# A change to a kernel

A Trainium2 kernel in Tile. Each change is traced through the code before it is run; then its result is given, and at the end why.

## The inputs

From the reference program:

~~~python
D_MODEL = 1024
BATCH = 1
SEQ = 1024
DEPTH = 2
DEC_BATCH = 8
DEC_SEQ = 16
PAST_LEN = 2048
CHUNK = 64
Q_BLOCK = 128
N_MIX_LAYERS = (DEPTH + 1) // 2
N_POOL_LAYERS = DEPTH // 2
A_DK = 128
A_DV = 128
A_HEADS = (D_MODEL // 2) // A_DV
A_W = A_HEADS * A_DK
B_DQK = 64
B_DV = 2 * B_DQK
B_HEADS = (D_MODEL // 2) // B_DV
B_W = B_HEADS * B_DV
IN_COLS = 4 * A_W + 3 * B_W
MIX_W = A_HEADS * A_DV + B_W
POOL_WINDOWS = (2, 4, 8, 16)
POOL_GROUP = D_MODEL // len(POOL_WINDOWS)
POOL_HIST = max(POOL_WINDOWS) - 1
D_FF = 256 * math.ceil(8 * D_MODEL / 3 / 256)
CONV_W = 3
NUM_BUCKETS = 32
MAX_DISTANCE = 128
DN_ALPHA = (2 * DEPTH) ** 0.25
DN_BETA = (8 * DEPTH) ** -0.25
LN_EPS = 1e-5
RMS_EPS = 1e-6
kernel_name = "hgrn2_diffattn_pool_convffn_stream"
_drawn_inputs = setup_inputs
def setup_inputs(seed: int = 0) -> dict:
    key = jax.random.key(seed)
    ks = jax.random.split(key, 24)
    nrm = lambda k, shape, s: jax.random.normal(k, shape, jnp.float32) * s
    return {
        "x_prompt": nrm(ks[0], (BATCH, SEQ, D_MODEL), 1.0),
        "x_sample": nrm(ks[1], (DEC_BATCH, DEC_SEQ, D_MODEL), 1.0),
        "cache_k": nrm(ks[2], (N_MIX_LAYERS, DEC_BATCH, PAST_LEN, B_HEADS, 2 * B_DQK), 1.0),
        "cache_v": nrm(ks[3], (N_MIX_LAYERS, DEC_BATCH, PAST_LEN, B_HEADS, B_DV), 1.0),
        "state_hgrn": nrm(ks[4], (N_MIX_LAYERS, DEC_BATCH, A_HEADS, A_DK, A_DV), 0.5),
        "state_pool": nrm(ks[5], (N_POOL_LAYERS, DEC_BATCH, POOL_HIST, D_MODEL), 1.0),
        "state_ffn_conv": nrm(ks[6], (DEPTH, DEC_BATCH, CONV_W - 1, D_FF), 1.0),
        "w_in_ab": nrm(ks[7], (N_MIX_LAYERS, D_MODEL, IN_COLS), D_MODEL ** -0.5),
        "w_out_ab": nrm(ks[8], (N_MIX_LAYERS, MIX_W, D_MODEL), DN_BETA * MIX_W ** -0.5),
        "lb_logits": nrm(ks[9], (N_MIX_LAYERS, A_W), 0.5),
        "hgrn_norm_g": 1.0 + nrm(ks[10], (N_MIX_LAYERS, A_W), 0.02),
        "diff_lambda": nrm(ks[11], (N_MIX_LAYERS, 4, B_DQK), 0.1),
        "diff_norm_g": 1.0 + nrm(ks[12], (N_MIX_LAYERS, B_DV), 0.02),
        "rel_bias": nrm(ks[13], (NUM_BUCKETS, B_HEADS), 0.2),
        "pool_w": nrm(ks[14], (N_POOL_LAYERS, len(POOL_WINDOWS), POOL_GROUP, POOL_GROUP), DN_BETA * POOL_GROUP ** -0.5),
        "pool_scale": 1.0 + nrm(ks[15], (N_POOL_LAYERS, D_MODEL), 0.02),
        "ffn_w_up": nrm(ks[16], (DEPTH, D_MODEL, 2 * D_FF), D_MODEL ** -0.5),
        "ffn_conv_w": nrm(ks[17], (DEPTH, CONV_W, D_FF), CONV_W ** -0.5),
        "ffn_conv_b": nrm(ks[18], (DEPTH, D_FF), 0.01),
        "ffn_w_down": nrm(ks[19], (DEPTH, D_FF, D_MODEL), DN_BETA * D_FF ** -0.5),
        "ln1_g": 1.0 + nrm(ks[20], (DEPTH, D_MODEL), 0.02),
        "ln1_b": nrm(ks[21], (DEPTH, D_MODEL), 0.01),
        "ln2_g": 1.0 + nrm(ks[22], (DEPTH, D_MODEL), 0.02),
        "ln2_b": nrm(ks[23], (DEPTH, D_MODEL), 0.01),
    }
def setup_inputs(seed=0):
    import zlib
    import numpy as np
    out = dict(_drawn_inputs(seed))
    spreads = {}
    factors = {'hgrn_norm_g': 8.0,
     'diff_norm_g': 8.0,
     'pool_scale': 8.0,
     'ffn_conv_b': 8.0,
     'ln1_b': 3.829,
     'ln2_b': 4.102}
    for name, (base, spread) in spreads.items():
        noise = np.random.default_rng([zlib.crc32(name.encode()), seed]).standard_normal(out[name].shape)
        drawn = base * np.exp(spread * noise) if base else spread * noise
        out[name] = __import__('jax').numpy.asarray(drawn.astype(out[name].dtype))
    for name, factor in factors.items():
        out[name] = (out[name] * factor).astype(out[name].dtype)
    return out
~~~

## The kernel

This version passes the check below. Parts that the changes do not touch are left out, as marked.

~~~python
import math
from contextlib import ExitStack
import numpy as np
import concourse.bass as bass
import concourse.tile as tile
from concourse import mybir
from concourse._compat import with_exitstack
F32 = mybir.dt.float32
F32R = mybir.dt.float32r
BF16 = mybir.dt.bfloat16
U8 = mybir.dt.uint8
AF = mybir.ActivationFunctionType
# ... lines 13 to 16 left out
D = 1024
SEQ = 1024
NS = 8
TS = 16
NTOK = SEQ + NS * TS
NT = NTOK // 128
NPT = SEQ // 128
KD = D // 128
FF = 2816
NF = FF // 128
PAST = 2048
H = 4
DQ = 64
ALPHA = 4.0 ** 0.25
LAM_INIT = 0.8 - 0.6 * math.exp(0.0)
LN_EPS = 1e-5
RMS_EPS = 1e-6
WINDOWS = (2, 4, 8, 16)
HIST = 15
NEG = -1e30
CHUNKS = ((0, 384), (384, 384), (768, 384))
# ... lines 38 to 43 stand in the diff
R1, R2, S3, R3, S4, R4, R5 = 1.523, 1.7, 5, 1.924, 6, 0.553, 1.669
def rel_bucket(rel):
    base = np.where(rel > 0, 16, 0)
    n = np.abs(rel)
    nf = np.maximum(n, 1).astype(np.float32)
    large = 8 + (np.log(nf / np.float32(8)) / np.float32(math.log(16.0)) * np.float32(8)).astype(np.int32)
    large = np.minimum(large, 15)
    return base + np.where(n < 8, n, large)
def shape_constants():
    c = {}
    c["ident"] = np.eye(128, dtype=np.float32)
# ... lines 55 to 89 left out
        same = s // 16 == t // 16
# ... lines 91 to 98 left out
def hybrid_stream_kernel(ctx: ExitStack, tc: tile.TileContext, i, o, k):
# ... lines 100 to 105 left out
    dr = ctx.enter_context(tc.tile_pool(name="dr", bufs=1, space=DRAM))
    wp = pool_of(ctx, "w", 4)
# ... lines 108 to 115 left out
    def x_parts(stack):
        xp = pool_of(stack, "xp", 1, side="right")
        return [xp.tile([128, KD, NTOK], F32R, name=n) for n in ("xh", "xl")]
    x1_s = ctx.enter_context(ExitStack())
    xh, xl = x_parts(x1_s)
    def bank(shape, name):
        return ps.tile(shape, F32, tag="b", name=name)
    def mm(out, a, b, start, stop):
        nc.tensor.matmul(out, a, b, start=start, stop=stop, skip_group_check=True)
    def mm3(out, ah, al, bh, bl, first, last):
        mm(out, ah, bh, first, False)
        mm(out, ah, bl, False, False)
        mm(out, al, bh, False, last)
    def tr(out, in_, n=128):
        nc.tensor.matmul(out, in_, ident[:n, :n], is_transpose=True)
    def split(hi, lo, src, sub=None):
        nc.scalar.copy(hi, src)
        (sub or nc.vector).tensor_tensor(lo, src, hi, ALU.subtract)
    def raw_tile(name="raw"):
        return wp.tile([128, 1024], F32, tag="raw", name=name, bufs=3)
    def split_half(src, sub=None):
        hi = wp.tile([128, 512], F32R, tag="wh", name="hi", bufs=8)
        lo = wp.tile([128, 512], F32R, tag="wl", name="lo", bufs=8)
        split(hi, lo, src, sub or nc.gpsimd)
        return hi, lo
    def load_blocks(src, n, sub=None):
        raw = raw_tile()
        nc.sync.dma_start(raw.rearrange("p (a b) -> p a b", a=src.shape[1]), src)
        return split_blocks(raw, n, sub)
    def split_blocks(raw, n, sub=None):
        hs, ls = [], []
        w = 1024 // n
        for c in range(2):
            hi, lo = split_half(raw[:, 512 * c:512 * c + 512], sub)
            hs += [hi[:, a:a + w] for a in range(0, 512, w)]
            ls += [lo[:, a:a + w] for a in range(0, 512, w)]
        return hs, ls
    def load_cols(w, c0, sub=None):
        hs, ls = [], []
        for q in range(2):
            h, lo = load_blocks(w[:, 4 * q:4 * q + 4, c0:c0 + 256], 4, sub)
            hs += h
            ls += lo
# ... lines 159 to 161 left out
    def load_up(l, c0, sub=None):
        return load_blocks(up_cols(l, c0), 8, sub)
    def load_dn(l, f):
        return load_blocks(i["ffn_w_down"][l, f * 128:(f + 1) * 128, :].unsqueeze(1), 2)
    def to_xt(src, t0):
        for j in range(0, KD, 4):
            p = bank([128, 4, 128], "pxt")
            for q in range(4):
                tr(p[:, q, :], src[:, (j + q) * 128:(j + q + 1) * 128])
            split(xh[:, j:j + 4, t0:t0 + 128], xl[:, j:j + 4, t0:t0 + 128], p)
# ... lines 172 to 175 left out
    def rms_scale(ss, n):
        nc.scalar.activation(ss, ss, AF.Sqrt, scale=1.0 / n, bias=eps[:ss.shape[0], 1:2])
# ... lines 178 to 194 left out
    def store_rows():
        while rows_due:
            nc.sync.dma_start(*rows_due.pop(0))
    def ln_apply():
        while ln_due:
            ln_due.pop(0)()
    def layer_norm_last(lnp, acc_t, sums, g_bc, b_bc, out):
        st = lnp.tile([128, 4], F32, tag="lnst", name="st", bufs=3)
        xg = raw_tile("xg")
# ... lines 204 to 208 left out
        for j in range(2):
            cs = slice(512 * j, 512 * j + 512)
            nc.vector.scalar_tensor_tensor(acc_t[:, cs], xg[:, cs], st[:, 2:3], b_bc[:, cs], ALU.mult, ALU.add)
            nc.sync.dma_start(out[:, cs], acc_t[:, cs])
    def add_res(acc_t, cs, p, sum_col, alpha=ALPHA):
        nc.vector.scalar_tensor_tensor(acc_t[:, cs], acc_t[:, cs], alpha, p, ALU.mult, ALU.add, accum_out=sum_col)
    def bcast(pool, src, tag, name, bufs=1):
        t = pool.tile([128, D], F32, tag=tag, name=name, bufs=bufs)
        nc.sync.dma_start(t, src.partition_broadcast(128))
        return t
    def drain(g):
        for _ in g:
            pass
    def chain(*gens):
        for g in gens:
            yield from g
    def weave(main, side, per_step, skip=0):
        due = 0.0
        for n, _ in enumerate(main):
            if n >= skip:
                due += per_step
            while due >= 1.0:
                due -= 1.0
                next(side, None)
    fm_scr = dr.tile([NT, 128, 3, H, 128], F32, name="fm_scr")
# ... lines 234 to 239 left out
    t4_scr = [dr.tile([4, 2, 128, NTOK // 2], F32, name=f"t4_scr{l}") for l in range(2)]
# ... lines 241 to 243 left out
    def tm_unit(w, t, out):
        a = t * 128
        for kk in range(KD):
            mm3(out, xh[:, kk, a:a + 128], xl[:, kk, a:a + 128], w[0][kk], w[1][kk], kk == 0, kk == KD - 1)
            if kk == 3:
                yield
    def tm_group(st, name, c0, j, along=None, sub=None):
        w = load_cols(w_in, c0 + 256 * j, sub)
        cs = slice(256 * j, 256 * j + 256)
        for t0 in range(0, NT, 3):
            sg = st.tile([128, 3, 256], F32, tag="sg", name="sg")
            for tt in range(3):
                p = bank([128, 256], "ptm")
                for _ in tm_unit(w, t0 + tt, p):
# ... lines 258 to 265 left out
            if name == "ag":
                nc.scalar.activation(sg, sg, AF.Silu)
                nc.gpsimd.tensor_tensor(sg, sg, ga[:, cs].unsqueeze(1).to_broadcast([128, 3, 256]), ALU.mult)
            nc.sync.dma_start(
                tm_scr[name][j][t0 * 128:(t0 + 3) * 128, :].rearrange("(t p) c -> p t c", p=128), sg)
            if name in ("bk", "bv"):
                op, os_ = (o["k_p"], o["k_s"]) if name == "bk" else (o["v_p"], o["v_s"])
                m = min(3, NPT - t0)
                nc.sync.dma_start(
                    op[0, 0].rearrange("(t p) h c -> p t (h c)", p=128)[:, t0:t0 + m, cs], sg[:, 0:m, :])
                if m < 3:
                    nc.sync.dma_start(os_[0].rearrange("b q h c -> (b q) (h c)")[:, cs], sg[:, 2, :])
# ... lines 278 to 290 left out
    def fm_group(st, c0, which):
        wh, wl = load_cols(w_in, c0)
        for j in range(2):
            h = (c0 % 512) // 128 + j
            c = slice(j * 128, j * 128 + 128)
            z = st.tile([128, NTOK], F32, tag="fs", name="z", bufs=1)
            for (a, n) in CHUNKS:
                p = bank([128, n], "pfm")
                for kk in range(KD):
                    mm3(p, wh[kk][:, c], wl[kk][:, c], xh[:, kk, a:a + n], xl[:, kk, a:a + n],
                        kk == 0, kk == KD - 1)
                    if kk in (2, 5):
# ... lines 303 to 321 left out
    def setup_table(sa):
# ... lines 323 to 326 left out
        pt = bank([H, 384], "pt")
# ... lines 328 to 331 left out
    def setup_bias_loads(sa, pa):
# ... lines 333 to 336 left out
        for h in range(H):
            src = t_scr[h:h + 1, 0:256]
            nc.scalar.dma_start(hk[:, h, :], bass.AP(src.tensor, src.offset, [[1, 128], [1, 256]]))
            src = t_scr[h:h + 1, 112:272]
            for c in range(2):
                r0 = 32 * h + 16 * c
                nc.scalar.dma_start(hs[r0:r0 + 16, :], bass.AP(src.tensor, src.offset, [[1, 16], [1, 144]]))
        return flips, hk, hs
    def setup_bias(bias, flips, hk, hs):
        for h in range(H):
            pb = bank([128, 256], "pb")
# ... lines 348 to 350 left out
        pb = bank([128, 144], "pb")
        mm(pb, flips[:, 1, :], hs, True, True)
        nc.vector.tensor_copy(sbias, pb)
    def setup_lambda(ac):
        r = raw_tile("lam")
# ... lines 356 to 365 left out
        pl = bank([128, 1], "pl")
# ... lines 367 to 373 left out
    def setup_conv(l):
        r = raw_tile("r")
        for q, c0 in enumerate(range(0, FF, 1024)):
            n = min(1024, FF - c0)
            a, cs = 32 * q, slice(c0, c0 + n)
            nc.scalar.dma_start(r[a:a + 16, 0:n], i["state_ffn_conv"][l].rearrange("b j f -> (b j) f")[:, cs])
            nc.scalar.dma_start(r[a + 16:a + 19, 0:n], i["ffn_conv_w"][l][:, cs])
            nc.scalar.dma_start(r[a + 19:a + 20, 0:n], i["ffn_conv_b"][l:l + 1, cs])
        yield
        for q, c0 in enumerate(range(0, FF, 1024)):
            a, m = 32 * q, min(8, (FF - c0) // 128)
            pp = bank([128, m, 20], "pp")
# ... lines 386 to 390 left out
    def heads_prompt(sa, pa, bias, nlam, gb):
        head = {}
        live = {}
        def dup(n, h, g):
            assert (n, h // 2) in done
            dst = pa.tile([128, 4, 2, 2, DQ], F32, tag="dup", name="dup", bufs=2)
            hcs = slice((h % 2) * 128, (h % 2) * 128 + 128)
            src = tm_scr[n][h // 2][g * 512:(g + 1) * 512, hcs].rearrange("(t p) (c d) -> p t c d", p=128, c=2)
            for r in range(2):
                for c in range(2):
                    nc.sync.dma_start(dst[:, :, c, r, :], src[:, :, c, :])
            return dst
        def prep(h, g):
            if g == 0:
                hcs = slice((h % 2) * 128, (h % 2) * 128 + 128)
# ... lines 406 to 413 left out
            _, kh, kl, qs, _, _ = head[h]
            cols = slice(g * 512, (g + 1) * 512)
            kdup = dup("bk", h, g)
            qdup = dup("bq", h, g)
            for c in range(2):
                p = bank([128, 4, 128], "pkt")
                for t in range(4):
                    tr(p[:, t, :], kdup[:, t, c].rearrange("p r d -> p (r d)"))
                split(kh[:, c, cols], kl[:, c, cols], p.rearrange("p t c -> p (t c)"))
                p = bank([128, 4, 128], "pqt")
# ... lines 424 to 430 left out
        def scores(h, t):
            _, kh, kl, qs, _, _ = head[h]
            n = (t + 1) * 128
            parts = [(c0, min(512, n - c0)) for c0 in range(0, n, 512)]
            lsum = sa.tile([128, 2, 2], F32, tag="lsum", name="lsum")
            pr = []
            for c in range(2):
# ... lines 438 to 440 left out
                for j, (c0, w) in enumerate(parts):
                    s = bank([128, w], "s")
# ... lines 443 to 451 left out
                if len(parts) == 2:
# ... lines 453 to 455 left out
                for j, (c0, w) in enumerate(parts):
# ... lines 457 to 460 left out
            if len(parts) == 2:
# ... lines 462 to 467 left out
            A = pr[0]
            nc.vector.scalar_tensor_tensor(A[:, 0:n], pr[1][:, 0:n], f, A[:, 0:n], ALU.mult, ALU.add)
            live[h, t] = [A, rl]
        def transposes(h, t):
            A = live[h, t][0]
            ats = []
            for s0 in range(0, t + 1, 4):
                m = min(4, t + 1 - s0)
                p = bank([128, 4, 128], "pat")
                for j in range(m):
                    tr(p[:, j, :], A[:, (s0 + j) * 128:(s0 + j + 1) * 128])
                at = sa.tile([128, 4, 128], F32, tag="at", name="at", bufs=4)
# ... lines 480 to 482 left out
        def values(h, t):
            vt, _, _, _, ob, ssb = head[h]
            _, rl, ats = live.pop((h, t))
            po = bank([128, 128], "po")
# ... lines 487 to 676 left out
    def load_first_block():
        parts = [raw_tile("fm0").rearrange("p (w h t) -> p w h t", w=2, h=H) for _ in range(2)]
# ... lines 679 to 681 left out
    def hgrn(hg, hc, fm0, v0, before_last):
        masks = hc.tile([128, 8, 128], U8, name="masks")
        mraw = raw_tile()
# ... lines 685 to 691 left out
        def begin(bi):
            if bi == NPT:
                fm, v = fm0, v0
            else:
                fm = hg.tile([128, 3, H, 128], F32, tag="fm", name="fm", bufs=3)
                v = hg.tile([128, H, 128], F32, tag="v", name="v", bufs=3)
                load_block(bi, fm, v)
                fm = [fm[:, w] for w in range(3)]
            sf = hg.tile([128, H, 128], F32, tag="sf", name="sf", bufs=3)
            sc = hg.tile([128, H, 128], F32, tag="sc", name="sc", bufs=3)
            nc.gpsimd.memset(sc, 0.0)
            blk[bi] = dict(q=fm[0], P=fm[1], k=fm[2], v=v, sf=sf, sc=sc)
        def level_prep(bi, mi):
            B = blk[bi]
            q, P, kf, sf = B["q"], B["P"], B["k"], B["sf"]
# ... lines 707 to 725 left out
            B["qk", mi] = qk
        def put(bi, mi):
            B = blk[bi]
            mask = masks[:, mi:mi + 1, :].to_broadcast([128, H, 128])
            if mi == 7:
                p = bank([128, H, 128], "psc")
                for h in range(H):
                    mm(p[:, h, :], B["k"][:, h, :], B["q"][:, h, :], True, True)
                nc.vector.copy_predicated(B["sc"], mask, p)
                return
            m = LEVELS[mi]
            def second(x):
                return x.rearrange("p h (b two j) -> p h b two j", two=2, j=m)[:, :, :, 1, :]
            qk = B["qk", mi]
            p = bank([128, H, 64], "psc")
            if m < 32:
                for h in range(H):
                    mm(p[:, h, :].rearrange("p (b j) -> p b j", j=m), qk[:, h, :], second(qk)[:, h], True, True)
                nc.vector.copy_predicated(second(B["sc"]), second(mask), p.rearrange("p h (b j) -> p h b j", j=m))
            else:
                for b in range(64 // m):
                    r = slice(2 * m * b, 2 * m * b + m)
                    for h in range(H):
                        mm(p[r, h, m * b:m * b + m], qk[:, h, r], qk[:, h, 2 * m * b + m:2 * m * b + 2 * m], True, True)
                for b in range(64 // m):
                    r = slice(2 * m * b, 2 * m * b + m)
                    nc.scalar.copy(B["sc"][r, :, 2 * m * b + m:2 * m * b + 2 * m], p[r, :, m * b:m * b + m])
        def edge_prep(bi):
            B = blk[bi]
            qb = hg.tile([128, H, 128], F32, tag="qb", name="qb")
            kb = hg.tile([128, H, 128], F32, tag="kb", name="kb")
            nc.scalar.activation(qb, B["P"], AF.Exp)
            nc.scalar.activation(kb, B["sf"], AF.Exp)
# ... lines 759 to 763 left out
            nc.vector.tensor_tensor(kb, kb, B["k"], ALU.mult)
            nc.vector.tensor_tensor(qb, qb, B["q"], ALU.mult)
            B.update(qb=qb, kb=kb, fl=fl)
        def edge_tr(bi):
            B = blk[bi]
            pk = bank([128, H, 128], "pk")
            for h in range(H):
                tr(pk[:, h, :], B["kb"][:, h, :])
            kt = hg.tile([128, H, 128], F32, tag="kt", name="kt")
            nc.scalar.copy(kt, pk)
            B["kt"] = kt
# ... lines 775 to 780 left out
        def outputs(bi):
            B = blk.pop(bi)
            po = bank([128, H, 128], "po")
            for h in range(H):
                mm(po[:, h, :], B["sc"][:, h, :], B["v"][:, h, :], True, False)
                mm(po[:, h, :], B["qb"][:, h, :], S[:, h, :], False, True)
            pS = bank([128, H, 128], "pS")
            for h in range(H):
                mm(pS[:, h, :], B["kt"][:, h, :], B["v"][:, h, :], True, True)
            for h in range(H):
                nc.vector.scalar_tensor_tensor(S[:, h, :], S[:, h, :], B["fl"][:, h, 0:1], pS[:, h, :],
# ... lines 792 to 795 left out
        def outputs_streams(bi):
            B = blk.pop(bi)
            po = bank([128, H, 128], "po")
            for h in range(H):
                mm(po[:, h, :], B["sc"][:, h, :], B["v"][:, h, :], True, False)
                qe = hg.tile([128, 2, 4, 2, 16], F32, tag="qe", name="qe")
                nc.gpsimd.memset(qe, 0.0)
                qv = B["qb"][:, h, :].rearrange("p (j two q) -> p j two q", two=2, q=16)
                nc.vector.tensor_copy(qe[:, 0, :, 0, :], qv[:, :, 0, :])
                nc.vector.tensor_copy(qe[:, 1, :, 1, :], qv[:, :, 1, :])
                for half in range(2):
# ... lines 807 to 816 left out
                    (nc.gpsimd if half else nc.vector).tensor_tensor(vb, B["v"][:, h:h + 1, :].to_broadcast([128, 4, 128]),
                                            vmask[:, b0:b0 + 4].unsqueeze(2).to_broadcast([128, 4, 128]), ALU.mult)
                    pS = bank([128, 4, 128], "pS")
                    mm(pS, B["kt"][:, h, :], vb, True, True)
                    for b in range(4):
                        nc.vector.scalar_tensor_tensor(s0[:, b, :], s0[:, b, :], B["fl"][:, h, b0 + b:b0 + b + 1],
# ... lines 823 to 830 left out
        for n in range(len(work) + LAG + 1):
            if n < len(work):
                bi, w = work[n]
                if w == 0:
                    begin(bi)
# ... lines 836 to 856 left out
    st = pool_of(x1_s, "st_tm", 3, side="right")
# ... lines 858 to 863 left out
    ssa = per.tile([128, NT, H], F32, name="ssa")
    with ExitStack() as pr_s:
        pa = pool_of(pr_s, "pa", 1)
        sa = pool_of(pr_s, "sa", 2)
        bias = pa.tile([128, H, 256], F32, name="bias")
        setup = {}
        def bring_x(t):
# ... lines 871 to 874 left out
            to_xt(xt, t * 128)
        def first_steps(t):
            if t + 1 < NT:
# ... lines 878 to 888 left out
        def second_steps(t):
            if t == 2:
                setup_bias(bias, *setup["bias"])
            if t in (4, 6):
                setup[t] = setup_conv((t - 4) // 2)
                next(setup[t])
            if t in (6, 8):
                next(setup[t - 2])
        bring_x(0)
        drain(chain(tm_group(st, "bq", 2048, 0, first_steps, nc.vector), tm_group(st, "bk", 2560, 0, second_steps),
                    tm_group(st, "bv", 3072, 0)))
        nlam, coef = setup["lam"]
        side = heads_prompt(sa, pa, bias, nlam, gb)
        weave(chain(tm_group(st, "bq", 2048, 1), tm_group(st, "bk", 2560, 1), tm_group(st, "bv", 3072, 1)),
              side, R1)
        weave(chain(tm_group(st, "ai", 1024, 0), tm_group(st, "ai", 1024, 1), tm_group(st, "ag", 1536, 0)),
              side, R2)
        new = load_new()
        drain(side)
# ... lines 908 to 911 left out
    next(running)
    with ExitStack() as fm_s:
        stf = pool_of(fm_s, "st_fm", 1)
        weave(chain(fm_group(stf, 0, "q"), fm_group(stf, 512, "f"), fm_group(stf, 256, "q"),
# ... lines 916 to 930 left out
    def early_heads():
        w0.extend(load_cols(w_out, 0, nc.vector))
        gates = raw_tile("gates").rearrange("p (t h c) -> p t h c", t=2, h=H)
        for t in range(2):
            ot = raw_tile("ot").rearrange("p (h c) -> p h c", h=8)
            load_heads(t, ot)
            early[t] = ot, gate(t, gates[:, t])
    with ExitStack() as hg_s:
        hc = pool_of(hg_s, "hc", 1, side="right")
        hg = pool_of(hg_s, "hg", 2, side="right")
        for _ in range(S4):
            next(running)
        weave(hgrn(hg, hc, *first_block, early_heads), running, R4)
    more_act.clear()
    xh, xl = x_parts(ctx)
    cst = pool_of(ctx, "cst", 1, side="right").tile([128, NF, 18], F32, name="cst")
    acc_s = []
    def open_acc():
        acc_s.append(ExitStack())
        accp = pool_of(acc_s[0], "accp", 1)
        return [accp.tile([128, D], F32, name=f"acc{t}") for t in range(NT)]
    def load_acc(tiles, rows):
        for t in range(NT):
            nc.sync.dma_start(tiles[t], rows(t))
    def close_acc():
        acc_s.pop().close()
    def scr_rows(l, t):
        return x_scr[l][t * 128:(t + 1) * 128, :]
    with ExitStack() as ph:
        so = pool_of(ph, "so", 2, side="right")
        rms_scale(ssa.rearrange("p t h -> p (t h)"), 128)
        def fetch(t):
            if t not in early:
                ot = so.tile([128, 8, 128], F32, tag="ot", name="ot", bufs=3)
                load_heads(t, ot)
                early[t] = ot, gate(t, so.tile([128, H, 128], F32, tag="gate", name="gt"))
        def heads_norm(t):
            ot, gt = early.pop(t)
# ... lines 969 to 972 left out
        y0 = [raw_tile("y0").rearrange("p (t c) -> p t c", c=256) for _ in range(2)]
        w1 = []
        def first_columns():
            ots = {}
            for t in range(NPT + 3):
                if t == 4:
                    w1.append(load_cols(w_out, 256))
                if t < NPT:
                    fetch(t)
# ... lines 982 to 984 left out
                if 2 <= t < NPT + 2:
                    to_xt(ots.pop(t - 2), (t - 2) * 128)
                    yield
                if t >= 3:
                    p = bank([128, 256], "po")
                    for _ in tm_unit(w0, t - 3, p):
# ... lines 991 to 995 left out
        drain(running)
        at_s.close()
        acc = open_acc()
        load_acc(acc, x_rows)
        sp = pool_of(ph, "sp", 2, side="right")
        sums = sp.tile([128, NT, 4], F32, name="sums", bufs=1)
        def out_unit(w, t, j):
            p = bank([128, 256], "po")
            drain(tm_unit(w, t, p))
            add_res(acc[t], slice(256 * j, 256 * j + 256), p, sums[:, t, j:j + 1])
# ... lines 1006 to 1009 left out
        for t in range(NT):
            if t == 4:
                to_xt(last_ot, NPT * 128)
# ... lines 1013 to 1016 left out
            if t < NPT:
                add_res(acc[t], slice(0, 256), y0[t // 4][:, t % 4, :], sums[:, t, 0:1])
        w3 = load_cols(w_out, 768)
        g_bc = bcast(sp, i["ln1_g"][0], "g", "g_bc")
        b_bc = bcast(sp, i["ln1_b"][0], "bb", "b_bc")
        for t in range(3):
            out_unit(w2, t, 2)
        for t in range(NT):
            if t + 3 < NT:
                out_unit(w2, t + 3, 2)
            if t + 3 == NT - 1:
                first = [load_up(0, 0, nc.vector), load_up(0, FF, nc.vector)]
            ln_apply()
# ... lines 1030 to 1037 stand in the diff
             ("s1", "t1", 0, False), ("b1", "t4", 1, False), ("s4", "x11", 0, False))
    AHEAD = 5
    def ffn_up(l, acc, late, first, leave):
        ua_s = ExitStack()
        ua = pool_of(ua_s, "ua", 2, side="right")
        open_f = {}
        def begin(f):
            ext = ua.tile([128, 2 + SEQ + NS * 18], F32, tag="ext", name="ext")
            bb = ua.tile([128, NTOK], F32, tag="bb", name="bb")
            exs = ext[:, 2 + SEQ:].rearrange("p (b q) -> p b q", q=18)
            nc.vector.memset(ext[:, 0:2], 0.0)
            nc.vector.tensor_copy(exs[:, :, 0:2], prm[l][:, f, 0:16].rearrange("p (b j) -> p b j", j=2))
            open_f[f] = ext, exs, bb
            return ext, exs, bb
        def put_a(f, a, p, n):
            ext, exs, _ = open_f[f]
            m = max(0, min(n, SEQ - a))
            nc.scalar.copy(ext[:, 2 + a:2 + a + m], p[:, 0:m])
            if m < n:
                nc.scalar.copy(exs[:, :, 2:18], p[:, m:n].rearrange("p (b q) -> p b q", q=16))
        def conv(f):
            ext, exs, bb = open_f.pop(f)
            cw = [prm[l][:, f, 16 + j:17 + j] for j in range(4)]
            cv = ua.tile([128, NTOK], F32, tag="cv", name="cv", bufs=1)
            parts = [(cv[:, 0:SEQ], [ext[:, j:j + SEQ] for j in range(3)]),
                     (cv[:, SEQ:].rearrange("p (b q) -> p b q", q=16), [exs[:, :, j:j + 16] for j in range(3)])]
            for dst, tap in parts:
                nc.scalar.activation(dst, tap[0], AF.Identity, scale=cw[0], bias=cw[3])
            for dst, tap in parts:
                for j in (1, 2):
                    nc.vector.scalar_tensor_tensor(dst, tap[j], cw[j], dst, ALU.mult, ALU.add)
            yield
            nc.scalar.activation(cv, cv, AF.Silu)
            nc.gpsimd.tensor_copy(cst[:, f, 0:2], ext[:, SEQ:SEQ + 2])
            nc.gpsimd.tensor_copy(cst[:, f, 2:18].rearrange("p (b j) -> p b j", j=2), exs[:, :, 16:18])
            nc.vector.tensor_tensor(cv, cv, bb, ALU.mult)
# ... lines 1074 to 1105 stand in the diff
        tmp_s = ExitStack()
        tmp = pool_of(tmp_s, "tmp", 1)
        tt = {n: [tp.tile([128, 4, HALF], F32R, name=f"{n}{hl}") for hl in "hl"] for n in ("t1", "t2", "t3")}
        h0, h1 = slice(0, HALF), slice(HALF, NTOK)
        def temp(n):
            return tmp.tile([128, HALF], F32, tag=n, name=n)
        def combine(kk):
            A, B, C = temp("sa"), temp("sb"), temp("sc")
            nc.vector.tensor_tensor(A, xh[:, kk, h0], xl[:, kk, h0], ALU.add)
            nc.gpsimd.tensor_tensor(B, xh[:, kk, h1], xl[:, kk, h1], ALU.add)
            nc.gpsimd.tensor_tensor(C, xh[:, 4 + kk, h1], xl[:, 4 + kk, h1], ALU.add)
            nc.vector.tensor_tensor(A, B, A, ALU.subtract)
            nc.vector.tensor_tensor(B, C, B, ALU.subtract)
            nc.vector.tensor_tensor(C, C, A, ALU.subtract)
            yield
            for n, src in (("t3", B), ("t1", A), ("t2", C)):
                split(tt[n][0][:, kk], tt[n][1][:, kk], src)
            yield
            A, B = temp("sa"), temp("sb")
            nc.gpsimd.tensor_tensor(A, xh[:, 4 + kk, h0], xl[:, 4 + kk, h0], ALU.add)
            nc.vector.tensor_tensor(B, A, C, ALU.subtract)
            parts = [raw_tile("t4") for _ in range(2)]
            split(*[r[:, 0:HALF].bitcast(F32R) for r in parts], B)
            yield
            for n in range(2):
                nc.sync.dma_start(t4_scr[l][kk, n], parts[n][:, 0:HALF])
        def swap():
            for n, x in enumerate((xh, xl)):
                nc.sync.dma_start(x[:, 0:4, h1].bitcast(F32), t4_scr[l][:, n].rearrange("k p t -> p k t"))
        def tokens(n, q, c):
            cs = slice(c * (HALF // 2), (c + 1) * (HALF // 2))
            if n[0] == "t" and n != "t4":
                return [x[:, q, cs] for x in tt[n]]
            k0, side = {"x00": (0, 0), "x10": (4, 0), "x11": (4, 1), "t4": (0, 1)}[n]
            a = side * HALF + cs.start
            return [x[:, k0 + q, a:a + HALF // 2] for x in (xh, xl)]
        raws, wts = {}, {}
        def fetch(f, part):
            raw = raw_tile()
            nc.sync.dma_start(raw.rearrange("p (k c) -> p k c", c=128), up_cols(l, part * FF + f * 128))
            raws[f, part] = raw
        sums = {}
        def prepare(n):
            f, m = PLAIN + n // 7, n % 7
            if f >= NF:
                return
            name = SEVEN[m][0]
            a, b = raws[f, 0], raws[f, 1]
            up, lo = slice(0, 512), slice(512, 1024)
            if m == 1:
                sums[1] = temp("sa")[:, 0:512]
                sums[2] = temp("sb")[:, 0:512]
                nc.vector.tensor_tensor(sums[1], b[:, up], b[:, lo], ALU.add)
                nc.vector.tensor_tensor(sums[2], sums[1], a[:, up], ALU.subtract)
                nc.vector.tensor_tensor(b[:, up], a[:, up], b[:, up], ALU.subtract)
            if name == "s4":
                nc.vector.tensor_tensor(a[:, lo], a[:, lo], sums[2], ALU.subtract)
# ... lines 1163 to 1192 stand in the diff
        side = conv(PLAIN - 1)
        H2 = HALF // 2
        for n in range(n_last + 1):
            f, m = PLAIN + n // 7, n % 7
# ... lines 1197 to 1202 stand in the diff
                fetch(f + 2, 0)
            _, tok, bi, starts = SEVEN[m]
            ext, _, bb = open_f[f]
            wh, wl = wts.pop(n)
            for c in range(2):
                if starts:
                    banks[bi, c] = bank([128, H2], "pu")
                p = banks[bi, c]
                for q in range(4):
                    th, tl = tokens(tok, q, c)
                    mm3(p, wh[:, q], wl[:, q], th, tl, starts and q == 0, q == 3)
                a0, a1 = c * H2, HALF + c * H2
                e0, b0, b1 = ext[:, 2 + a0:2 + a0 + H2], bb[:, a0:a0 + H2], bb[:, a1:a1 + H2]
# ... lines 1216 to 1227 left out
                else:
                    put_a(f, a1, p, H2)
# ... lines 1230 to 1233 left out
            if m in (0, 1, 2, 3, 4):
                next(side, None)
            if m == 6:
                drain(side)
                side = conv(f)
        drain(side)
        ua_s.close()
    GROUPS = [(2 * n, 2 * n + 1) for n in range(9)] + [(18,), (19, 20, 21)]
    def ffn_down(l, last, ahead):
        d_s = ExitStack()
        acc = open_acc()
        cp = pool_of(d_s, f"fc{l}", 2)
        gpools = [pool_of(d_s, f"ga{l}", 2)]
        def fetch(f):
            w = load_dn(l, f)
            g = cp.tile([128, NTOK], F32, tag="graw", name="graw", bufs=1)
            nc.sync.dma_start(g, g_scr[l][f])
            gp = gpools[(f // 2) % 2]
            gh = gp.tile([128, NTOK], F32R, tag="gh", name="gh")
            gl = gp.tile([128, NTOK], F32R, tag="gl", name="gl")
            split(gh, gl, g)
            return f, w, gh, gl
        def down(fs, tiles=range(NT), finish=None):
            for t in tiles:
                ts = slice(t * 128, t * 128 + 128)
                sums = cp.tile([128, 2], F32, tag="sums", name="sums")
                for j in range(2):
                    cs = slice(512 * j, 512 * j + 512)
                    p = bank([128, 512], "pd")
                    if j:
                        ln_apply()
                    for n, (_, w, gh, gl) in enumerate(fs):
                        mm3(p, gh[:, ts], gl[:, ts], w[0][j], w[1][j], n == 0, n == len(fs) - 1)
                    if fs[0][0] == 0:
                        nc.vector.scalar_tensor_tensor(acc[t][:, cs], acc[t][:, cs], ALPHA, p, ALU.mult, ALU.add)
                    elif finish is None:
                        nc.vector.tensor_tensor(acc[t][:, cs], acc[t][:, cs], p, ALU.add)
                    else:
                        add_res(acc[t], cs, p, sums[:, j:j + 1], 1.0)
# ... lines 1273 to 1275 left out
        ready = [fetch(f) for f in GROUPS[0]]
        load_acc(acc, lambda t: scr_rows(l, t))
        yield acc
        gpools.append(pool_of(d_s, f"gb{l}", 2, side="right"))
        cq = pool_of(d_s, f"fd{l}", 1, side="right")
        for n, group in enumerate(GROUPS[:-1]):
            nxt, todo = [], list(GROUPS[n + 1])
            for t, _ in enumerate(down(ready)):
                if t in (1, 4, 6) and todo:
                    nxt.append(fetch(todo.pop(0)))
# ... lines 1286 to 1291 left out
        b_bc = raw_tile("b_bc")
        nc.sync.dma_start(b_bc, i["ln2_b"][l].partition_broadcast(128))
        def finish(t, sums):
            if not last:
                layer_norm(cp, acc[t], sums, g_bc, b_bc)
                if t >= LATE:
                    to_xt(acc[t - LATE], (t - LATE) * 128)
                return
            y = o["y_p"][0, t * 128:(t + 1) * 128, :] if t < NPT else o["y_s"].rearrange("b q d -> (b q) d")
            if t in FAST:
                ln_apply()
                layer_norm_last(cp, acc[t], sums, g_bc, b_bc, y)
            else:
                layer_norm(cp, acc[t], sums, g_bc, b_bc)
                ln_due.append(lambda: nc.sync.dma_start(y, acc[t]))
        if last:
            drain(down(tail, range(NT), finish))
        else:
            drain(down(tail[:1], range(NT - 3, NT)))
            drain(down(tail, range(NT - 3), finish))
            ahead()
            drain(down(tail[1:], range(NT - 3, NT), finish))
# ... lines 1314 to 1317 left out
    def conv_state(l, n, pool):
        c0 = 512 * n
        if c0 >= FF:
            return
        m = min(512, FF - c0)
        p = bank([18, 512], "pc")
# ... lines 1324 to 1329 left out
    def conv_ffn(l, last, acc, late, first, ahead=None):
        down = ffn_down(l, last, ahead)
        got = []
        ffn_up(l, acc, late, first, lambda: got.append(next(down)))
        drain(down)
        return got[0]
    def load_bands(pool, j0, n):
        band = pool.tile([128, n, 4, 128], F32R, name=f"band{j0}")
        for j in range(0, n, 2):
            m = min(2, n - j)
            raw = raw_tile()
# ... lines 1341 to 1343 left out
    def load_pool_weights():
        sc_bc = raw_tile("sc_bc")
        nc.sync.dma_start(sc_bc, i["pool_scale"][0].partition_broadcast(128))
        ws = []
        for gp in range(2):
            raw = raw_tile()
# ... lines 1350 to 1359 left out
    def pool_mixer(acc, late, ws):
        with ExitStack() as ph:
# ... lines 1362 to 1365 left out
            b_bc = raw_tile("b_bc")
# ... lines 1367 to 1369 left out
            hh = pw.tile([128, KD, 120], F32R, name="hh")
            hl = pw.tile([128, KD, 120], F32R, name="hl")
            def bring_history():
                hist = raw_tile("hist")
                nc.sync.dma_start(hist[0:120, :], i["state_pool"][0].rearrange("b j d -> (b j) d"))
                for j in range(0, KD, 4):
                    p = bank([128, 4, 120], "ph")
                    for q in range(4):
                        tr(p[:, q, :], hist[0:120, (j + q) * 128:(j + q + 1) * 128], 120)
                    split(hh[:, j:j + 4], hl[:, j:j + 4], p)
            def project(fh, fl, n):
                uh = sp.tile([n, D], F32R, tag="uh", name="uh", bufs=3)
                ul = sp.tile([n, D], F32R, tag="ul", name="ul", bufs=3)
                for j in range(2):
                    p = bank([n, 2, 256], "pu")
                    for gg in range(2):
                        g = 2 * j + gg
                        for kk in range(2):
                            f = 2 * g + kk
                            mm3(p[:, gg, :], fh[:, f, :], fl[:, f, :], ws[g][0][kk], ws[g][1][kk], kk == 0, kk == 1)
                    cs = slice(512 * j, 512 * j + 512)
                    split(uh[:, cs], ul[:, cs], p.rearrange("p g c -> p (g c)"))
                return uh, ul
            def windows(t, terms):
                sums = sp.tile([128, 4], F32, tag="sums", name="sums")
                if t == 0:
                    nc.scalar.mul(acc[t], acc[t], ALPHA)
                for j in range(2):
                    p = bank([128, 2, 256], "py")
                    for gg in range(2):
                        g = 2 * j + gg
                        cs = slice(256 * g, 256 * g + 256)
                        n = 0
                        for bm, us in terms:
                            for u in us:
                                mm(p[:, gg, :], bm[:, g, :], u[:, cs], n == 0, n == 2 * len(terms) - 1)
                                n += 1
                        if t == 0:
                            nc.vector.scalar_tensor_tensor(acc[t][:, cs], p[:, gg, :], rc[:, g:g + 1], acc[t][:, cs],
                                                           ALU.mult, ALU.add, accum_out=sums[:, g:g + 1])
                    if t:
                        add_res(acc[t], slice(512 * j, 512 * j + 512), p.rearrange("p g c -> p (g c)"),
# ... lines 1412 to 1414 left out
                layer_norm(sp, acc[t], sums, g_bc, b_bc, nc.gpsimd if t in PG else None, scr_rows(1, t))
            us = {}
            for n in range(NT + 1):
# ... lines 1418 to 1420 left out
                if n == 6:
                    first = [load_up(1, 0, nc.vector), load_up(1, FF, nc.vector)]
                if n == NPT:
                    us[n] = project(hh, hl, 120)
                else:
                    a = min(n, NPT) * 128
                    us[n] = project(xh[:, :, a:a + 128], xl[:, :, a:a + 128], 128)
                ln_apply()
                if n == 0:
                    nc.sync.dma_start(o["pool_p"][0, 0], acc[NPT - 1][128 - HIST:128, :])
                    for b in range(NS):
                        nc.sync.dma_start(o["pool_s"][0, b], acc[NT - 1][16 * b + 1:16 * b + 16, :])
                if late and n < 3:
                    t = late.pop(0)
                    to_xt(acc[t], t * 128)
                if n == 1:
# ... lines 1437 to 1452 stand in the diff
        "ln1_g", "ln1_b", "ln2_g", "ln2_b"]
_OUTS = [("y_p", (1, 1024, 1024)), ("y_s", (8, 16, 1024)),
         ("k_p", (1, 1, 1024, 4, 128)), ("v_p", (1, 1, 1024, 4, 128)), ("hgrn_p", (1, 1, 4, 128, 128)),
         ("pool_p", (1, 1, 15, 1024)), ("conv_p", (2, 1, 2, 2816)),
         ("k_s", (1, 8, 16, 4, 128)), ("v_s", (1, 8, 16, 4, 128)), ("hgrn_s", (1, 8, 4, 128, 128)),
         ("pool_s", (1, 8, 15, 1024)), ("conv_s", (2, 8, 2, 2816))]
def kernel(**inputs):
    import concourse.bacc as bacc
    from concourse.bass_utils import run_bass_kernel_spmd
    nc = bacc.Bacc("TRN2", target_bir_lowering=False, num_devices=1)
    arrays, ins, consts, outs = {}, {}, {}, {}
    for name in _INS:
        a = np.ascontiguousarray(inputs[name])
        arrays[f"in_{name}"] = a
        ins[name] = nc.dram_tensor(f"in_{name}", a.shape, mybir.dt.from_np(a.dtype), kind="ExternalInput").ap()
    for name, a in shape_constants().items():
        a = np.ascontiguousarray(a)
        arrays[f"const_{name}"] = a
        consts[name] = nc.dram_tensor(f"const_{name}", a.shape, mybir.dt.from_np(a.dtype), kind="ExternalInput").ap()
    for name, shape in _OUTS:
        outs[name] = nc.dram_tensor(f"out_{name}", shape, F32, kind="ExternalOutput").ap()
# ... lines 1474 to 1476 left out
    return tuple(r.results[0][f"out_{name}"] for name, _ in _OUTS)
~~~

## The check

Each version is built for the chip and then run in the instruction-level simulator with its race detector on. The run must end, and the outputs must be finite and agree with the reference within bounds. A version can fail by a data race, a semaphore race, a deadlock, NaN or inf, wrong values, a read of memory that it has not written, or a refusal by the build. The simulator fills memory that was never written with NaN and refuses most reads of bytes that still belong to an earlier tile. Tile gives a tile its slot at its first write; tiles of one tag take their slots in the order in which the code first writes them, while other ready work may be reordered; a deadlock over slots is found when the kernel is built.

## Change 1, to the kernel above

~~~diff
--- before.py
+++ after.py
@@ -38,6 +38,7 @@
 LEVELS = (1, 2, 4, 8, 16, 32, 64)
 LAST = 3
 LATE = 3
+LATE_UP = 6
 FAST = (6, 7, 8)
 PG = (1, 2, 8)
 OG = (4, 5, 7)
@@ -1030,8 +1031,8 @@
             out_unit(w3, t, 3)
             nc.vector.tensor_tensor(sums[:, t, 0:2], sums[:, t, 0:2], sums[:, t, 2:4], ALU.add)
             layer_norm(sp, acc[t], sums[:, t], g_bc, b_bc, nc.gpsimd if t in OG else None, scr_rows(0, t))
-            if t >= LATE:
-                to_xt(acc[t - LATE], (t - LATE) * 128)
+            if t >= LATE_UP:
+                to_xt(acc[t - LATE_UP], (t - LATE_UP) * 128)
     HALF = NTOK // 2
     PLAIN = 3
     SEVEN = (("a0", "x00", 0, True), ("s3", "t3", 1, True), ("s2", "t2", 0, False), ("a1", "x10", 2, True),
@@ -1074,32 +1075,31 @@
             yield
             yield
             nc.sync.dma_start(g_scr[l][f], cv)
-        def plain(f, w, order):
-            _, _, bb = begin(f)
-            for part, c in order:
-                a, n = CHUNKS[c]
-                p = bank([128, n], "pu")
-                for kk in range(KD):
-                    mm3(p, w[part][0][kk], w[part][1][kk], xh[:, kk, a:a + n], xl[:, kk, a:a + n],
-                        kk == 0, kk == KD - 1)
-                if part == 0:
-                    put_a(f, a, p, n)
-                else:
-                    nc.vector.tensor_copy(bb[:, a:a + n], p)
-                yield
-        u = plain(0, first, [(0, 0), (0, 1), (1, 0), (1, 1), (0, 2), (1, 2)])
-        for s in range(6):
-            next(u)
-            if s == 0:
-                ln_apply()
-            if s == 1:
+        def plain(f, w, part, c):
+            a, n = CHUNKS[c]
+            p = bank([128, n], "pu")
+            for kk in range(KD):
+                mm3(p, w[part][0][kk], w[part][1][kk], xh[:, kk, a:a + n], xl[:, kk, a:a + n],
+                    kk == 0, kk == KD - 1)
+            if part == 0:
+                put_a(f, a, p, n)
+            else:
+                nc.vector.tensor_copy(open_f[f][2][:, a:a + n], p)
+        begin(0)
+        begin(1)
+        for c in range(3):
+            for f, part in ((0, 0), (0, 1), (1, 0), (1, 1)):
+                if c == 0 and f == 1 and part == 0:
+                    second = [load_up(l, 128), load_up(l, FF + 128)]
+                plain(f, second if f else first, part, c)
+                if c == 0:
+                    ln_apply()
+                if c < 2 and (f, part) != (0, 0) and late:
+                    t = late.pop(0)
+                    to_xt(acc[t], t * 128)
+            if c == 0:
                 store_rows()
-            if s in (1, 2, 3) and late:
-                t = late.pop(0)
-                to_xt(acc[t], t * 128)
-            if s == 3:
-                second = [load_up(l, 128), load_up(l, FF + 128)]
-        drain(u)
+        third = [load_up(l, 256), load_up(l, FF + 256)]
         close_acc()
         tt_s = ExitStack()
         tp = pool_of(tt_s, "tt", 1)
@@ -1163,30 +1163,25 @@
             src = {"a0": a[:, up], "a1": a[:, lo], "b1": b[:, lo], "s1": sums.get(1), "s2": sums.get(2),
                    "s3": b[:, up], "s4": a[:, lo]}[name]
             wts[n] = [x.rearrange("p (k c) -> p k c", c=128) for x in split_half(src)]
-        both = [(p, c) for p in range(2) for c in range(3)]
         side = chain(*[combine(kk) for kk in range(4)])
-        third = []
-        for f, w in ((1, second), (2, third)):
-            u = plain(f, w, both)
-            cv = conv(f - 1)
-            for s in range(6):
-                next(u)
-                if s in (0, 2):
-                    next(cv, None)
-                if f == 1 and s == 4:
-                    third += [load_up(l, 256), load_up(l, FF + 256)]
-                if f == 2 and s in (1, 2):
-                    fetch(PLAIN, s - 1)
-                if f == 2 and s >= 4:
-                    prepare(s - 4)
-                for _ in range(2 if f == 1 else 1):
-                    next(side, None)
-            drain(u)
-            drain(cv)
+        for _ in range(2):
+            next(side)
+        cv = chain(conv(0), conv(1))
+        begin(2)
+        for s in range(6):
+            plain(2, third, s // 3, s % 3)
+            for _ in range(2 if s < 4 else 1):
+                next(cv, None)
+            if s in (0, 1):
+                fetch(PLAIN, s)
+            if s >= 3:
+                prepare(s - 3)
+            for _ in range(3):
+                next(side, None)
         drain(side)
-        swap()
+        drain(cv)
         fetch(PLAIN + 1, 0)
-        for n in range(2, AHEAD):
+        for n in range(3, AHEAD):
             prepare(n)
         banks = {}
         n_last = 7 * (NF - PLAIN) - 1
@@ -1197,6 +1192,8 @@
             if m == 0:
                 begin(f)
             prepare(n + AHEAD)
+            if n == 2:
+                swap()
             if m == 0 and f + 1 < NF:
                 fetch(f + 1, 1)
             if m == 2 and f + 2 < NF:
@@ -1437,16 +1434,16 @@
                     windows(0, [(band[:, 0], us[0])])
                 elif 1 < n <= NPT:
                     windows(n - 1, [(band[:, 1], us[n - 1]), (band[:, 2], us[n - 2])])
-                if n > LATE:
-                    to_xt(acc[n - 1 - LATE], (n - 1 - LATE) * 128)
+                if n > LATE_UP:
+                    to_xt(acc[n - 1 - LATE_UP], (n - 1 - LATE_UP) * 128)
             windows(NPT, [(band_s[:, 0], us[NT]), (band_s[0:120, 1], us[NPT])])
         return first
     got = {}
     def ahead_weights():
         got["ws"] = load_pool_weights()
-    acc = conv_ffn(0, False, acc, list(range(NT - LATE, NT)), first, ahead_weights)
+    acc = conv_ffn(0, False, acc, list(range(NT - LATE_UP, NT)), first, ahead_weights)
     first = pool_mixer(acc, list(range(NT - LATE, NT)), got["ws"])
-    conv_ffn(1, True, acc, list(range(NT - LATE, NT)), first)
+    conv_ffn(1, True, acc, list(range(NT - LATE_UP, NT)), first)
 _INS = ["x_prompt", "x_sample", "cache_k", "cache_v", "state_hgrn", "state_pool", "state_ffn_conv",
         "w_in_ab", "w_out_ab", "lb_logits", "hgrn_norm_g", "diff_lambda", "diff_norm_g", "rel_bias",
         "pool_w", "pool_scale", "ffn_w_up", "ffn_conv_w", "ffn_conv_b", "ffn_w_down",
~~~

### Trace

1. The hunks, in order.
- Constants: `LATE_UP = 6` is new; `LATE = 3` stays.
- Output projection: the in-loop `to_xt` moves from lag 3 to lag 6; it writes `xh`/`xl` columns and uses "b" banks.
- `ffn_up` head: `plain` becomes a function of one (f, part, c); `begin(0)` and `begin(1)` come first; the loop runs c outermost over f 0 and 1; `second` loads inside it, `third` after it; `late` pops follow.
- `ffn_up` middle: the loop over f 1 and 2 becomes one loop over f = 2; conv(0) and conv(1) are chained; `combine` gets two early steps; `prepare` runs 0 to 2 there and 3, 4 after.
- Seven-product loop: `swap()` moves to n == 2, after `prepare(n + AHEAD)`.
- `pool_mixer` tail and the call sites: lag 6, and `late` lists of six tiles for both `conv_ffn` calls; `pool_mixer` keeps `LATE`.

2. Which tiles does each path transpose? Output loop: t runs 0..8 with NT = 9, so `t >= 6` gives tiles 0, 1, 2. The late list is `range(3, 9)`, that is 3..8. Together all nine. In `pool_mixer`, n runs 0..9 and `n > 6` gives n = 7, 8, 9, hence tiles n-7 = 0, 1, 2. The late list for layer 1 is 3..8 again. The `late` that enters `pool_mixer` is `range(6, 9)`, matching `finish` of `ffn_down`, which still uses `t >= LATE`. All tiles are covered once.

3. Are x columns written before use? CHUNKS[0] is columns 0..383, tiles 0, 1, 2: ready. At c = 0 the pops happen for (0,1), (1,0), (1,1): tiles 3, 4, 5, covering 384..767. At c = 1 the pops come after each of (0,1), (1,0), (1,1): tiles 6, 7, 8, covering 768..1151. At c = 1 the products read 384..767, complete; at c = 2 they read 768..1151, complete. `late` is empty after c = 1.

4. In `pool_mixer`, does `to_xt` of tile 0 overwrite xh columns still to be projected? `project` at n reads `a = min(n, NPT) * 128`; for n = 7 it reads tile 7; n = 8 uses history; n = 9 reads tile 8. Writes at n = 7, 8, 9 go to tiles 0, 1, 2, projected long before. Later lag only moves the writes later. Closed.

5. Is acc[t] normalised before its transpose? `layer_norm` may defer work into `ln_due`, and `ln_apply` pops all. In the output loop tile 8's normalisation is queued at t = 8, after the `ln_apply()` of that trip, and applied in `ffn_up` after `plain(0, first, 0, 0)` since `if c == 0: ln_apply()`. Tile 8 is transposed at c = 1. In `pool_mixer`, `windows(NPT, ...)` queues tile 8 last; same closure. Tiles 3..5 at c = 0 were applied earlier or at that first `ln_apply()`, which precedes the first pop. The transposes read normalised data.

6. `store_rows()` runs once after c = 0. The rows it drains are those queued by `layer_norm`'s last argument, whose code is left out; all queued normalisations have been applied by c = 0, and the list drains completely. It precedes `close_acc()`. `load_acc(acc, lambda t: scr_rows(l, t))` comes in `ffn_down`, after. Closed.

7. acc lifetime: `close_acc()` comes after every `to_xt(acc[...])`, the last at c = 1. `pool_of(tt_s, "tt", 1)` follows, reusing that space, with Tile tracking the overlap.

8. Weight slots. `load_up` calls `load_blocks`, one raw tile ("raw", bufs=3), then two halves each of "wh" and "wl" with bufs=8. `first` is two calls: 4 wh, 4 wl. `second`: 4 more, 8 in use. `third` at 4 more takes the slots of `first`. Its first writes come after the loop, where `first`'s last reader, plain(0, first, 1, 2), has been issued. They wait on reads earlier in program order: no cycle. Then `prepare(0)` takes one pair, reusing `second`'s oldest slot; `second` is last read by plain(1, second, 1, 2), earlier. At the loop's s = 3, 4, 5, prepare(0..2) take three of `second`'s four slots. prepare(3) takes the fourth; prepare(4) takes the oldest slot of `third`, after all of plain(2). Closed.
In the seven loop, `prepare(n + AHEAD)` runs before `wts.pop(n)` is read: live n..n+5, six pairs of eight.

9. Does `second` come too late or collide at load? At c = 0, f = 1, part = 0 the load is issued before its use. Before it, `w3` users are done: `w3 = load_cols(w_out, 768)` took 4 pairs and `w2` 4; `first` replaced `w2` at `t + 3 == NT - 1`, whose last unit was just issued. `second` replaces `w3`, last read by `out_unit(w3, 8, 3)`. In pool, `load_pool_weights` is partly left out; `second` there formerly came during plain(0) too, before nothing later of the mixer. Closed as far as printed.

10. "raw" tag, bufs=3, in-order first writes. Sequence: second's two, third's two, then fetch(PLAIN,0), fetch(PLAIN,1) at s = 0, 1, which stay live for prepare(0..6). The third slot serves `temp`-side `combine`, which takes two raw tiles per kk: `parts = [raw_tile("t4") for _ in range(2)]`. That is the place to run by hand.

11. Side steps: `combine` yields three times, plus the end. A chain of four resumes as: next 1 → kk0 first yield; next 2 → second yield; next 3 → raw tiles and split, third yield; next 4 → DMA for kk0, then kk1's first yield; 5 second; 6 t4; 7 DMA and kk2 first; 8; 9 t4 of kk2; 10 DMA, kk3 first; 11; 12 t4 of kk3; 13 the DMA and stop. Two nexts occur before the loop. s = 0: fetch(3,0), then nexts 3, 4, 5: t4 of kk0. s = 1: fetch(3,1), then nexts 6, 7, 8: t4 of kk1. s = 2: 9, 10, 11: t4 of kk2. s = 3: prepare(0), then 12, 13, 14: t4 of kk3, its DMA, finished.

12. Raw allocation order: third a, b (slots x, y in some rotation); F0 = fetch(3,0); t4 kk0 hi, lo; F1 = fetch(3,1); kk1 hi, lo; kk2 hi, lo; kk3 hi, lo; then fetch(4,0) and on. Is a tag's slot rotating or from a free pool? If slots rotate strictly, tile number k waits for tile k-3. F0 then is needed to release for the third tile after it, F1 (F0, h0, l0, F1). F0's readers: `prepare(0)` reads `a[:, up]`, and later m = 1, m = 3 and the s4 step read a, to prepare(6), at the seven loop. F1's write would precede prepare(0) waiting on F0's release, which needs prepare(6)'s read on vector/scalar, after prepare(1) which reads b = F1. That would be a cycle. With a free pool, F0 holds one slot, h0/l0 the other two, and F1 takes the first of those released. The Tile page states that slots are allocated from a free pool, so F1 waits for h0's store.

13. After F1: F0 and F1 both hold slots, until prepare(6). One slot is left. kk1 needs two raw tiles, hi and lo, at next 6. `split(hi, lo, src)` writes hi by `nc.scalar.copy(hi, src)`, then lo by a subtract that reads hi and writes lo. So hi takes the third slot and lo needs a fourth. hi is not released until its readers finish: the subtract, and the DMA to `t4_scr`. The subtract cannot start without lo's slot. lo's slot can come from F0, F1 or hi.

14. Could F0 or F1 be released earlier? F0 = `raws[3, 0]` is read at m = 0 (`a[:, up]`), m = 1, m = 2 via sums, m = 3 (`a[:, lo]`), and "s4" writes `a[:, lo]`. SEVEN ends with s4 at m = 6, so F0 lives to prepare(6). F1 is read to b1 at m = 5. prepare(3), (4) come after the loop; prepare(5) at seven-loop n = 0, prepare(6) at n = 1. Do those depend on kk1's lo? They are later instructions. `prepare(5)` takes a wh slot: pair number 5 (the sixth) replaces `third` slots, released after plain(2), whose products need xh/xl only. Instructions that merely sit later on the same engine could be reordered by the scheduler, since it orders by priority among ready work.

15. Question: can the scheduler run prepare(0..6) ahead of kk1's lo? Same-tag order on raw gives: after F1 the next raw first writes are h1, l1. prepare(0..4) use "wh"/"wl" and `temp("sa")`, `temp("sb")`. The pool `tmp` has bufs 1: `sums[1] = temp("sa")`, first written in prepare(1), comes after the "sa" temps of combine kk1, kk2, kk3 in tag order. kk1's second `temp("sa")` and `temp("sb")` are already written or writable; but kk1's B = `temp("sb")` is read by `split`, whose subtract needs lo, so "sb" stays held. kk2's `temp("sb")` waits on it, then kk3's, then `sums[2]`. prepare(2) reads `sums[2]`, and s4 in prepare(6) reads it: `a[:, lo] - sums[2]`. So F0's last reader waits on `sums[2]`, which waits for "sb", which waits on l1, which waits for a raw slot.

16. F1's way out: prepare(5) reads `b[:, lo]` (b1); prepare(1) also writes `sums[2]` after `sums[1]`, but F1's readers are sums[1], the in-place `b[:, up]` subtract, s3 and b1. `sums[1]` takes "sa" after kk2's and kk3's "sa" tiles. kk2's first A in "sa" is read by its second step's split and by `C - A`; C needs B in "sb" through `tensor_tensor(B, C, B)`; B is a "sb" tile, blocked behind kk1's unreleased B. kk2's A subtraction `tensor_tensor(A, B, A)` needs that B. So kk2's "sa" never releases, and `sums[1]` never gets a slot. F1's readers cannot run. The cycle is closed: l1 → slot of F0/F1/h1 → sums → "sa"/"sb" → split of kk1 → l1.

17. Did the earlier schedule differ? There the side ran two steps per s during f = 1, twelve steps, so all four t4 pairs were allocated by s = 5 of f = 1, and the fetches came at f = 2. Only kk3's store remained. The new interleaving puts fetches ahead of three t4 pairs.

18. Remaining places, briefly. `swap()` at n = 2 writes `x[:, 0:4, h1]`; the "t4" product is at m = 5, and combine's h1 reads precede; x00, x10, x11 read other halves or blocks. `ext` and `bb`, two buffers each: begin(2) takes the `ext` slot of f = 0; conv(0) is drained across s = 0, 1 while begin(2)'s first writes precede conv(0)'s reads in program order. begin(2) writes `ext[:, 0:2]` with slot f = 0 unreleased until conv(0) reads it; those reads do not depend on f = 2, except through `cv` with bufs=1, so another wait but not itself a printed cycle.

19. Weighing: the raw-slot cycle involves counts only: three slots, two held by F0 and F1 across `prepare(6)`, and a pair that needs two at once. It holds under a free pool and under rotation alike. The build should find it before any simulation. The forecast is a deadlock over slots.

Verdict before the run: it deadlocks (chance of passing: 4 in 100).

### Result

The version deadlocked.

~~~text
DeadlockException: Deadlock detected!
Tile sb_11776 (needed by I-11779, InstTensorTensor from kernel.py::1115) is waiting for a slot of tag 'sb' (without tag= or offset=, a tile's tag is its name) of pool 'tmp' (bufs=1); all of that tag's slots are held by sb_11766.
Tile sa_11821 (needed by I-11823, InstTensorTensor from kernel.py::1125) is waiting for a slot of tag 'sa' (without tag= or offset=, a tile's tag is its name) of pool 'tmp' (bufs=1); all of that tag's slots are held by sa_11775.
Tile sc_11833 (needed by I-11836, InstTensorTensor from kernel.py::1116) is waiting for a slot of tag 'sc' (without tag= or offset=, a tile's tag is its name) of pool 'tmp' (bufs=1); all of that tag's slots are held by sc_11777.
Tile t4_11770 (needed by I-11772, InstTensorTensor from kernel.py::134) is waiting for a slot of tag 'raw' of pool 'w' (bufs=3); all of that tag's slots are held by raw_11702, raw_11763, t4_11769.
Tile ext_12450 (needed by I-12452, InstMemset from kernel.py::1049) is waiting for a slot of tag 'ext' (without tag= or offset=, a tile's tag is its name) of pool 'ua' (bufs=2); all of that tag's slots are held by ext_11962, ext_12207.
If the tiles on a line above must be live at the same time, raise bufs= for their tag or give some of them another tag.
  line 1471, in kernel: with tile.TileContext(nc) as tc:
~~~

## Trying a fix

Step 13 found it: with `bufs=3`, `raw_11702` and `raw_11763` are the two `fetch` tiles, `t4_11769` is the hi tile of kk1, and `t4_11770` is its lo. Every pair must precede the second fetch, which must still precede `prepare(0)`, since that reads both `raws` entries.

~~~diff
--- before.py
+++ after.py
@@ -1173,9 +1173,9 @@
             for _ in range(2 if s < 4 else 1):
                 next(cv, None)
-            if s in (0, 1):
-                fetch(PLAIN, s)
+            if s in (2, 3):
+                fetch(PLAIN, s - 2)
             if s >= 3:
                 prepare(s - 3)
-            for _ in range(3):
+            for _ in range(4):
                 next(side, None)
         drain(side)
~~~

Four resumptions per trip reach the pairs of kk0 and kk1 at s = 0, kk2 at s = 1 and kk3 at s = 2. The first fetch then leaves two of three slots for kk3; the second comes at s = 3, before `prepare(0)`. Every combine temporary precedes `sums[1]` and `sums[2]`. Slot counts and space totals are unchanged. The risk is a fault hidden behind the deadlock, perhaps around the later `swap()`; its printed readers look consistent, so passing is likely. Chance of passing: 82 in 100.

The patched version passed the check.

The pass confirms that with the pairs ahead of the second fetch the build orders the kernel; it does not test either edit alone, and the patched version was not run on a chip. The patch cures the fault for the check and keeps the change, giving up two trips of lead on both first fetches. "Every pair must precede the second fetch" holds only while the pairs and the fetches share a "raw" tag of three slots.

## Why change 1 failed

A tile's slot is free only after its last use, so tiles of one tag that must be live together may not outnumber its slots, unless a holder's last reader can run first. The rule comes from the deadlock message and `bufs=3`. The passing kernel kept it by taking thirteen side steps, twelve at f = 1 and one at f = 2, s = 0, before its first fetch.

On a chip. The build stops while the instructions are being ordered, so no program exists and nothing reaches a chip.

The trace in hindsight. Steps 13, 15 and 16 decided it.

False words:
- Step 10, "stay live for prepare(0..6)": true of the a tile; the b tile is last read at `prepare(5)`, as step 14 says. Steps 13 ("until prepare(6)") and 19 ("across `prepare(6)`") repeat the error.
- Step 14, "m = 2 via sums": a is not read there; `sums[2]` reads `a[:, up]` at m = 1.
- Step 18, "except through `cv` with bufs=1": conv(0) writes the first `cv` tile of its pool, so its reads wait on nothing of f = 2 there.
- Step 19, "involves counts only": by steps 15 and 16 the fetched tiles stay held because the "sa"/"sb" chain blocks their later readers. "Under rotation alike" is false too: by step 12, under rotation F1 would wait for the slot of F0, so the two could not hold slots at once and the cycle would be another one.

The result settles step 12's doubt: both fetched tiles hold slots at once, so slots come from a free pool. The patched version passed with the later `swap()` and `begin(2)` as the change placed them, so step 18's places hid no second fault that the check finds. Steps 5, 6 and 9 rested partly on left-out lines.

To carry over. When a change moves loads that stay live ahead of a helper taking several tiles of the same tag, count slots at each of that helper's calls, then check whether the holders' last readers wait, directly or through other slots, for the blocked instruction.
